# A change to a kernel

A Trainium2 kernel in Tile. Each change is traced through the code before it is run; then its result is given, and at the end why.

## The inputs

From the reference program:

~~~python
D_MODEL = 1024
BATCH = 1
SEQ = 512
DEPTH = 1
N_META = 16
SSM_WIDTH = D_MODEL // 2
SSM_GROUP = 16
SSM_GROUPS = SSM_WIDTH // SSM_GROUP
SSM_STATE = 64
MLSTM_WIDTH = D_MODEL // 2
MLSTM_HEADS = 4
MLSTM_HEAD_DIM = MLSTM_WIDTH // MLSTM_HEADS
MLSTM_CHUNK = 64
QK_CONV = 4
FFN_DIM = 2816
FFN_CONV = 3
NORM_EPS = 1e-6
PAD_LOG_INPUT_GATE = -1e4
IN_WIDTHS = (SSM_WIDTH, MLSTM_WIDTH, MLSTM_WIDTH, MLSTM_WIDTH, MLSTM_WIDTH, MLSTM_HEADS, MLSTM_HEADS, D_MODEL, D_MODEL)
IN_SPLITS = tuple(int(s) for s in np.cumsum(IN_WIDTHS)[:-1])
N_IN = int(sum(IN_WIDTHS))
HEAD_DIM = 64
N_HEADS = D_MODEL // HEAD_DIM
N_MOBA = N_HEADS // 4
N_FOX = (N_HEADS - N_MOBA) // 2
N_DIL = N_HEADS - N_MOBA - N_FOX
N_ALIBI = N_MOBA + N_DIL
MOBA_BLOCK = 256
MOBA_TOPK = 3
MOBA_QCHUNK = 32
FOX_QBLOCK = 128
DIL_PAIRS = ((128, 1), (512, 4), (2048, 16))
DIL_BLOCK = 128
D_FF = 4 * D_MODEL
QKV_COLS = 3 * D_MODEL
FOX_GATE_COLS = N_FOX * HEAD_DIM
W_MOBA = N_MOBA * HEAD_DIM
EPS = 1e-6
def setup_inputs(seed=0):
    out = dict(first_inputs(seed))
    for name, value in second_inputs(seed + 1).items():
        if name != "x":
            out[name + "_2"] = value
    return out
def setup_inputs(seed=0):
    import zlib
    import numpy as np
    out = dict(_drawn_inputs(seed))
    spreads = {}
    factors = {'g_mix_post': 3.292,
     'ssm_lambda_re': 8.0,
     'b_qk_conv': 4.444,
     'g_head_norm': 3.896,
     'g_ffn_pre': 3.214,
     'g_ffn_post': 4.757,
     'b_ffn_conv': 4.746,
     'attn_norm_2': 5.109,
     'b_forget_2': 3.489,
     'q_gain_2': 8.0,
     'k_gain_2': 8.0,
     'out_gain_2': 6.346,
     'mlp_norm_2': 4.356}
    for name, (base, spread) in spreads.items():
        noise = np.random.default_rng([zlib.crc32(name.encode()), seed]).standard_normal(out[name].shape)
        drawn = base * np.exp(spread * noise) if base else spread * noise
        out[name] = __import__('jax').numpy.asarray(drawn.astype(out[name].dtype))
    for name, factor in factors.items():
        out[name] = (out[name] * factor).astype(out[name].dtype)
    return out
~~~

## The kernel

This version passes the check below. Parts that the changes do not touch are left out, as marked.

~~~python
import math
from contextlib import ExitStack
import numpy as np
import concourse.bass as bass
import concourse.tile as tile
from concourse import mybir
from concourse._compat import with_exitstack
F = mybir.dt.float32
R = mybir.dt.float32r
I32 = mybir.dt.int32
AF = mybir.ActivationFunctionType
OP = mybir.AluOpType
PSUM = bass.MemoryType.PSUM
D = 1024
L = 528
S = 512
HF = 258
EPS = 1e-6
NEG = -1e30
G, NP, GH, NCH = 32, 64, 16, 66
VEC = {}
_n = 0
# ... lines 23 to 30 left out
NVEC = _n
def layout(i):
# ... lines 33 to 37 left out
    def cols(a):
        a = a.reshape(-1)
        return a.reshape(-1, 128).T
    vec = np.zeros((128, NVEC), f4)
    def put(name, a):
        b, e = VEC[name]
        vec[: a.shape[0], b : b + a.shape[1]] = a
# ... lines 45 to 64 left out
    cr, ci = (i[k][0].transpose(2, 0, 1) for k in ("ssm_c_re", "ssm_c_im"))
    o["ssm"] = np.stack([np.concatenate(p, axis=0).reshape(128, G * GH)
                         for p in ((br, bi), (bi, br), (cr, ci), (ci, cr))], axis=1)
    def tiles(w):
        k, m = w.shape
        return w.reshape(k // 128, 128, m // 128, 128).transpose(2, 1, 0, 3).reshape(m // 128, 128, k)
# ... lines 71 to 88 left out
    def tok(w):
        return w.reshape(8, 128, 256).transpose(1, 0, 2).reshape(128, 2048)
# ... lines 91 to 107 left out
OUT_SHAPE = (8, 128, S)
class Core:
    def __init__(self, tc, ctx, I, O, dbg=False):
        self.dbg = dbg
        self.wpx, self.wi = None, 0
        self.tc, self.nc, self.I, self.O, self.ctx = tc, tc.nc, I, O, ctx
        nc = tc.nc
        self.cp = ctx.enter_context(tc.tile_pool(name="const", bufs=1))
        self.wp = ctx.enter_context(tc.tile_pool(name="weights", bufs=2))
        self.xp = ctx.enter_context(tc.tile_pool(name="xn", bufs=1))
        self.sp = ctx.enter_context(tc.tile_pool(name="small", bufs=2))
        self.sp.tile([128, 8], F, name="pad", bufs=1)
        self.ones = self.cp.tile([128, 1], F, name="ones")
        nc.vector.memset(self.ones, 1.0)
        self.vec = self.cp.tile([128, NVEC], F, name="vec")
        nc.scalar.dma_start(self.vec, I["vec"])
        warm = self.cp.tile([128, 1], F, name="warm")
        nc.scalar.activation(warm, self.ones, AF.Square)
        self.idn = self.cp.tile([128, 128], F, name="idn")
# ... lines 127 to 129 left out
        self.xh = self.xp.tile([128, 8, L], R, name="xh")
        self.xl = self.xp.tile([128, 8, L], R, name="xl")
        self.x2h, self.x2l = (x.rearrange("p k n -> p (k n)")[:, : 8 * S].rearrange("p (k n) -> p k n", n=S)
                              for x in (self.xh, self.xl))
    def v(self, name, c=0, n=1, p=128):
        b = VEC[name][0]
        return self.vec[:p, b + c : b + c + n]
    def split_w(self, src, n, eng=None, parts=None):
        nc = self.nc
        self.wi += 1
        wp = self.wpx if self.wpx is not None and self.wi % 2 else self.wp
        raw = self.wp.tile([128, 1024], F, name="wr", tag="wr", bufs=3)
        dst = raw[:, :n]
        nc.sync.dma_start(dst if len(src.shape) == 2 else dst.rearrange("p (m k) -> p m k", m=src.shape[1]), src)
        hi, lo = parts or (wp.tile([128, 1024], R, name=nm, tag=nm, bufs=2) for nm in ("wh", "wl"))
        nc.scalar.copy(hi[:, :n], raw[:, :n])
        (eng or nc.vector).tensor_sub(lo[:, :n], raw[:, :n], hi[:, :n].bitcast(F))
        return hi.rearrange("p (k m) -> p k m", m=128), lo.rearrange("p (k m) -> p k m", m=128)
    def mm3(self, outs, w, kt, xh, xl, first=True, last=True, order=None):
        hi, lo = w
        order = order or range(kt)
        for k in order:
            for t, (a, x) in enumerate(((hi, xh), (hi, xl), (lo, xh))):
                for p, o in enumerate(outs):
                    self.mm = self.nc.tensor.matmul(o, a[:, k, :], x(k, p), start=first and k == order[0] and t == 0,
                                                    stop=last and k == order[-1] and t == 2)
    def rsqrt(self, v, n):
        nc, sp = self.nc, self.sp
        i = sp.tile([128, n], I32, name="rs_i", tag=f"rs_i{n}")
# ... lines 159 to 161 left out
        h = sp.tile([128, 2, n], F, name="rs_h", tag=f"rs_h{n}")
        a = sp.tile([128, n], F, name="rs_a", tag=f"rs_a{n}")
        for it, (p, q) in enumerate(((0.703952253, 2.38924456 * 0.703952253), (0.5 * 1.000000317, 1.5 * 1.000000317))):
# ... lines 165 to 167 left out
            y2 = sp.tile([128, n], F, name="rs_y", tag=f"rs_y{n}")
# ... lines 169 to 171 left out
    def tok_rstd(self, ps, acc, starts, scale=1.0 / D, spin=None):
        nc, n = self.nc, len(starts)
        for i, a in enumerate(acc):
            last = self.tok_sum(ps, a, starts, i == 0, i == len(acc) - 1)
            if spin is not None and spin[i]:
                self.spin(*spin[i], last)
        return self.tok_finish(ps, n, scale)
    def tok_sum(self, ps, a, starts, first, last):
        for j, s in enumerate(starts):
            ins = self.nc.tensor.matmul(ps[:, j : j + 1], a[:, s : s + 128], self.ones, start=first and j == 0,
                                        stop=last, skip_group_check=True)
        return ins
    def tok_finish(self, ps, n, scale=1.0 / D):
        nc = self.nc
        v = self.sp.tile([128, n], F, name="ms", tag=f"ms{n}")
        nc.vector.tensor_scalar(v, ps[:, :n], scale, EPS, op0=OP.mult, op1=OP.add)
        return self.rsqrt(v, n)
    def bcast_cols(self, cols, placed):
        for j, o in placed:
            ins = self.nc.tensor.transpose(o, cols[:, j : j + 1].to_broadcast([128, 128]), self.idn)
        return ins
    def spin(self, ps, n, after=None):
        with self.tc.issue_after(after.ins) if after is not None else ExitStack():
            for _ in range(n):
                self.nc.tensor.matmul(ps[:, :128], self.idn, self.idn, start=True, stop=True, skip_group_check=True)
    def exp_small(self, x, n):
        nc, sp = self.nc, self.sp
        def t(nm, d=F):
            return sp.tile([128, n], d, name=nm, tag=f"{nm}{n}", bufs=1)
# ... lines 201 to 217 left out
HEADTOK = (14, 270)
def mixer(c):
    nc, tc, I = c.nc, c.tc, c.I
    V, A, P = nc.vector, nc.scalar, nc.gpsimd
    xh, xl = c.xh, c.xl
    with ExitStack() as ctx:
        mp = ctx.enter_context(tc.tile_pool(name="mix", bufs=1))
        c.m4 = mp.tile([128, 128], F, name="m4")
        c.mB = mp.tile([16, 128], F, name="mB")
# ... lines 227 to 229 left out
        pd, pm = c.pd, c.pm
        def dense_ps():
            return pd.tile([128, 2, 512], F, name="d", tag="d")
        def misc():
            return pm.tile([128, 512], F, name="m", tag="m")
        hp = ctx.enter_context(tc.tile_pool(name="heads", bufs=1))
        dr = ctx.enter_context(tc.tile_pool(name="restack", bufs=2, space=bass.MemoryType.DRAM))
        fctx = ctx.enter_context(ExitStack())
        fs = fctx.enter_context(tc.tile_pool(name="front", bufs=1))
        ssm = Ssm(c, hp, fs, misc, dr)
        with tc.tile_pool(name="xin", bufs=7, side="right") as xi:
            xts = []
            wgh = Mlstm.gate_weights(c, hp)
            for k in range(8):
                xt = xi.tile([128, L], F, name="xt")
                nc.sync.dma_start(xt, I["hT"][k])
                if k == 7:
                    w0 = c.split_w(I["w1"][0], 1024)
# ... lines 248 to 252 left out
            for k in range(8):
                sq = xi.tile([128, L], F, name="sq", tag="sq" if k % 2 else f"acc{k}", bufs=2 if k % 2 else 1)
# ... lines 255 to 260 left out
        rstd = mp.tile([128, L], F, name="rstd")
        rst2 = mp.tile([128, 2, HF], F, name="rst2")
# ... lines 263 to 270 left out
        def proj_full(idx, w=None):
            w = w or c.split_w(I["w1"][idx], 1024)
            ps = dense_ps()
            c.mm3([ps[:, 0, :264], ps[:, 1, :264]], w, 8,
                  lambda k, p: xh[:, k, 264 * p : 264 * p + 264], lambda k, p: xl[:, k, 264 * p : 264 * p + 264])
            return ps
        def proj_part(src, n=1024, a=None, b=None):
            w = c.split_w(src, n)
            ps = dense_ps()
            if a is None:
                fa = lambda k, p: xh[:, k, HEADTOK[p] : HEADTOK[p] + HF]
                fb = lambda k, p: xl[:, k, HEADTOK[p] : HEADTOK[p] + HF]
            else:
                fa, fb = (lambda k, p: a[:, k, p]), (lambda k, p: b[:, k, p])
            c.mm3([ps[:, 0, :HF], ps[:, 1, :HF]], w, n // 128, fa, fb)
            return ps
        fs2 = fctx.enter_context(tc.tile_pool(name="front2", bufs=1))
        ssm.fs2 = fs2
        ml = Mlstm(c, hp, misc, rstd, proj_full, proj_part, rst2)
        ml.wgh = wgh
        ml.gates()
        ssm.load()
        coeffs, first, root = ssm.coeffs(), ml.proj(0), c.root
        for m in range(4):
            with tc.high_priority():
                w = c.split_w(I["w1"][m], 1024) if m else w0
            ps = proj_full(m, w)
            u = fs2.tile([128, 8, NCH], F, name="u", tag="sa", bufs=2)
            for p in range(2):
                V.tensor_tensor(u[:, ::-1, 33 * p : 33 * p + 33].rearrange("p j c -> p c j"),
                                ps[:, p, :264].rearrange("p (c j) -> p c j", j=8),
                                rstd[:, 264 * p : 264 * p + 264].rearrange("p (c j) -> p c j", j=8), op=OP.mult)
            ssm.load_u(m, u)
            with tc.issue_after(root.ins) if m else ExitStack():
                if m < 2:
                    next(coeffs, None)
        ssm.pads()
        for m in range(4):
            next(first, None)
            ssm.prep(m)
            if m:
                ssm.inputs(m - 1)
        ssm.inputs(3)
        ssm.recur()
        ssm.powers()
        first = ml.proj(1)
        ml.rows(fs2)
        for m in range(4):
            next(first, None)
            with tc.issue_after(ml.last.ins):
                ssm.ctable(m)
            with tc.issue_after(c.mm.ins):
                ssm.intra(m)
        for _ in first:
            pass
        fctx.close()
        bctx = ctx.enter_context(ExitStack())
        bp = bctx.enter_context(tc.tile_pool(name="yb", bufs=1))
        ybh = bp.tile([128, 4, 2, HF], R, name="ybh")
        ybl = bp.tile([128, 4, 2, HF], R, name="ybl")
        cctx = ctx.enter_context(ExitStack())
        ml.cp = cctx.enter_context(tc.tile_pool(name="core", bufs=1))
        ml.consts()
        gp = cctx.enter_context(tc.tile_pool(name="gates", bufs=1))
        yctx = ctx.enter_context(ExitStack())
        yp = yctx.enter_context(tc.tile_pool(name="ya", bufs=1, side="right"))
        ya = hp.tile([128, 2, 4, 2, HF], R, name="ya", tag="A17")
        yah, yal = ya[:, 0], ya[:, 1]
        mgh = hp.tile([128, 8, 2, HF], R, name="mgh", tag="B18")
        mgl = [None] * 8
        def glu():
            yas = yield from ssm.back(yp)
            for m in range(4):
                for p in range(2):
                    t = yas[:, m, HEADTOK[p] : HEADTOK[p] + HF]
                    A.copy(yah[:, m, p], t)
                    V.tensor_sub(yal[:, m, p], t, yah[:, m, p].bitcast(F))
            yield
            for m in range(4):
                ps = proj_part(I["wglu"][m], 512, yah, yal)
                sg = yp.tile([128, 2, HF], F, name="sg", tag="sg", bufs=2)
                A.activation(sg, ps[:, :, :HF], AF.Sigmoid)
# ... lines 353 to 356 left out
            for m in range(4):
                for p in range(2):
                    t = yas[:, m, HEADTOK[p] : HEADTOK[p] + HF]
                    A.copy(yah[:, m, p], t)
                    V.tensor_sub(yal[:, m, p], t, yah[:, m, p].bitcast(F))
        def merge(m):
            sig = []
            for j in range(2):
                ps = proj_part(I["w1"][20 + 2 * m + j])
                own = m == 0 or m == 1 and j == 0
                sg = (gp if own else hp).tile([128, 2, HF], F, name=f"sg{j}", tag=f"sig{m}{j}" if own else "sig",
                                              bufs=1 if own else 7)
                V.tensor_mul(sg, ps[:, :, :HF], rst2)
                A.activation(sg, sg, AF.Sigmoid)
                sig.append(sg)
            yield
            for j, (a, b) in enumerate(((yah, yal), (ybh, ybl))):
                ps = proj_part(I["wab"][m, j], 512, a, b)
                V.tensor_mul(sig[j], ps[:, :, :HF], sig[j])
            P.tensor_add(sig[0], sig[0], sig[1])
            A.copy(mgh[:, m], sig[0])
            mgl[m] = hp.tile([128, 2, HF], R, name="mgl", tag="qkv", bufs=11)
            V.tensor_sub(mgl[m], sig[0], mgh[:, m].bitcast(F))
        side = glu()
        weave([ml.core(0, ybh, ybl), ml.proj(2)])
        weave([ml.core(1, ybh, ybl), ml.proj(3)])
        pipe = [merge(m) for m in range(8)]
        weave([ml.core(2, ybh, ybl)], side, pipe[:2], limit=3, skip=1)
        weave([ml.core(3, ybh, ybl)], side, pipe[2:4])
        for _ in side:
            pass
        for m in range(9):
            if 3 < m < 8:
                next(pipe[m])
            if m:
                for _ in pipe[m - 1]:
                    pass
# ... lines 394 to 396 left out
        rp = c.ctx.enter_context(tc.tile_pool(name="resid", bufs=1, side="right"))
        c.x1 = y = rp.tile([128, 8, 2, HF], F, name="x1")
        rp.tile([128, 72], F, name="rpad")
        c.wpx = c.fctx.enter_context(tc.tile_pool(name="fweights", bufs=2, side="right"))
        op = ctx.enter_context(tc.tile_pool(name="merge", bufs=2))
# ... lines 402 to 411 left out
        for m in range(8):
            xr = op.tile([128, 2, HF], F, name="xr", tag="xr", bufs=4)
            for p in range(2):
                nc.sync.dma_start(xr[:, p], I["hT"][m][:, HEADTOK[p] : HEADTOK[p] + HF])
            t = op.tile([128, 2, HF], F, name="pt", tag="pt", bufs=2)
            for p, ps in enumerate((pa, pb)):
                V.scalar_tensor_tensor(t[:, p], y[:, m, p], c.v("g_mix_post", m), ps[:, 2 * p : 2 * p + HF],
                                       op0=OP.mult, op1=OP.mult)
# ... lines 420 to 428 left out
        with tc.high_priority():
            ffn_rstd = pre.finish(misc(), (0, 128, 256, 384, 388))
            rr = c.xp.tile([128, 2, HF], F, name="ffn_rstd", tag="rrow")
# ... lines 432 to 437 left out
    return rr
def weave(gens, side=None, once=(), limit=99, skip=0):
    live, once = list(gens), list(once)
    while live or once:
        for g in list(live):
            if next(g, live) is live:
                live.remove(g)
        skip -= 1
        if side is not None and limit > 0 and skip < 0:
            next(side, None)
            limit -= 1
        if once:
            next(once.pop(0))
class SumSq:
    def __init__(self, c, pool, n, count, eng=None, direct=1):
        self.c, self.pool, self.n, self.count, self.k, self.direct = c, pool, n, count, 0, direct
        self.eng = eng or c.nc.gpsimd
        self.parts = []
    def add(self, y, a=1):
        c = self.c
        if self.k == 0:
            sq = self.pool.tile([128, self.n], F, name="nacc", tag="nacc", bufs=1)
        elif self.direct > 1 and self.k >= self.count - self.direct:
            sq = self.pool.tile([128, self.n], F, name="ndir", tag="tab", bufs=3)
        else:
            sq = self.pool.tile([128, self.n], F, name="nsq", tag="nsq", bufs=2)
# ... lines 464 to 470 left out
    def __init__(self, c, pool, n, count=8, eng=None, direct=1):
        super().__init__(c, pool, n, count, eng, direct)
# ... lines 473 to 488 left out
    def __init__(self, c, pool, n, g, direct=1):
        super().__init__(c, pool, n, 8, direct=direct)
        self.g = g
    def part(self, k, x, a=slice(0, 2)):
        c, nc = self.c, self.c.nc
        if self.n == S:
            h, l = (t[:, k].rearrange("p (a b) -> p a b", a=2)[:, a] for t in (c.x2h, c.x2l))
        else:
            h, l = (t[:, k].rearrange("p (a b) -> p a b", a=2)[:, a, :HF] for t in (c.xh, c.xl))
        nc.scalar.activation(h, x[:, a], AF.Copy, scale=c.v(self.g, k))
        nc.vector.scalar_tensor_tensor(l, x[:, a], c.v(self.g, k), h.bitcast(F), op0=OP.mult, op1=OP.subtract)
    def split(self, k, x):
        self.part(k, x)
        self.add(x, 2)
    def finish(self, ps, starts):
        return self.c.tok_rstd(ps, self.parts, starts)
class Ssm:
    def __init__(self, c, pool, front, misc, dram):
        self.c, self.ss, self.misc, self.dr = c, front, misc, dram
        self.hp = pool
        ss = front
        self.rb = ss.tile([128, 2, G, GH], F, name="ssm_b", tag="t4", bufs=2)
        self.rc = ss.tile([128, 2, G, GH], F, name="ssm_c")
        self.CA = pool.tile([128, G, 9, GH], F, name="CA", tag="B18")
        self.X = pool.tile([128, 2, G, NCH], F, name="X", tag="A17")
        self.Yi = pool.tile([128, G, NCH], F, name="Yi")
        self.AR = pool.tile([128, 2, 2, G], F, name="AR")
        self.U, self.ws, self.tm = {}, {}, {}
    def pads(self):
        ss, dram = self.ss, self.dr
        z = ss.tile([GH, 8, 112], F, name="z", tag="t4", bufs=2)
        self.c.nc.vector.memset(z, 0.0)
        self.kd = []
        for i in range(4):
            kd = dram.tile([GH, 8, 240], F, name="kd", tag=f"kd{i}", bufs=1)
            self.c.nc.scalar.dma_start(kd[:, :, :112], z)
            self.kd.append(kd)
    def load(self):
        nc, I = self.c.nc, self.c.I
        nc.sync.dma_start(self.rb.rearrange("p a g h -> p a (g h)"), I["ssm"][:, 0:2])
        nc.sync.dma_start(self.rc.rearrange("p a g h -> p a (g h)"), I["ssm"][:, 2:4])
    def t32(self, nm, n=G, dt=F):
        return self.ss.tile([128, n], dt, name=nm, tag=f"sm{n}", bufs=13)
    def coeffs(self):
        c, nc, ss = self.c, self.c.nc, self.ss
        V, A = nc.vector, nc.scalar
# ... lines 535 to 558 left out
        pr = ss.tile([128, 9, G], F, name="pr")
        pi = ss.tile([128, 9, G], F, name="pi")
# ... lines 561 to 564 left out
        for lo, n in ((1, 1), (2, 2), (4, 4)):
# ... lines 566 to 569 left out
            m1 = ss.tile([128, 4, G], F, name="m1", tag="cm", bufs=2)
# ... lines 571 to 573 left out
            m2 = ss.tile([128, 4, G], F, name="m2", tag="cm", bufs=2)
# ... lines 575 to 595 left out
        self.BB1 = ss.tile([128, G, GH], F, name="BB1")
        self.BB2 = ss.tile([128, G, GH], F, name="BB2")
        m3 = ss.tile([128, G, GH], F, name="m3", tag="m34")
        def bc(x):
            return x.unsqueeze(2).to_broadcast([128, G, GH])
        rc = self.rc[:, 0].rearrange("p g h -> p (g h)")
        V.tensor_scalar_mul(rc, rc, sg)
# ... lines 603 to 605 left out
        m4 = ss.tile([128, G, GH], F, name="m4", tag="m34")
# ... lines 607 to 611 left out
        self.pis = ss.tile([128, 9, G], F, name="pis")
# ... lines 613 to 617 left out
    def powers(self):
        V = self.c.nc.vector
        self.pin = self.fs2.tile([128, 9, G], F, name="cpow", tag="ws", bufs=2)
        V.tensor_scalar_mul(self.pin.rearrange("p e g -> p (e g)"), self.pi.rearrange("p e g -> p (e g)"), -1.0)
    def table(self, eng, out, tmp, x1, x2, p1, p2, gs, e0, ne):
        n = 8
        shp = [128, n, ne, GH]
        def xb(x):
            return x[:, gs : gs + n].unsqueeze(2).to_broadcast(shp)
        def pb(p):
            return p[:, e0 : e0 + ne, gs : gs + n].rearrange("p e g -> p g e").unsqueeze(3).to_broadcast(shp)
        eng.tensor_tensor(tmp, xb(x2), pb(p2), op=OP.mult)
        eng.tensor_tensor(out, xb(x1), pb(p1), op=OP.mult)
        eng.tensor_tensor(out, out, tmp, op=OP.add)
    def load_u(self, m, u):
        nc = self.c.nc
        U = self.U[m] = self.hp.tile([128, 8, NCH], F, name="U", tag="qkv", bufs=11)
        ud = self.dr.tile([8, 128, NCH], F, name="ud", tag="ud")
        nc.scalar.dma_start(ud.rearrange("r p c -> p r c"), u)
        nc.scalar.dma_start(U.rearrange("p g c -> p (g c)"), ud.rearrange("r (h g) c -> (r h) (g c)", g=8))
    def prep(self, m):
        c, nc, ss, misc = self.c, self.c.nc, self.ss, self.misc
        V, A = nc.vector, nc.scalar
        gs = 8 * m
        wt = ss.tile([128, 8, 8, GH], F, name="wt", tag="t4", bufs=2)
        tmp = ss.tile([128, 8, 8, GH], F, name="tmp", tag="tt", bufs=1)
        self.table(V, wt, tmp, self.BB1, self.BB2, self.pr, self.pis, gs, 0, 8)
        self.kernel(m, wt)
        ws = self.fs2.tile([128, 8, 128], F, name="ws", tag="ws", bufs=2)
        for q in range(2):
            ps = misc()
            for j in range(4):
                nc.tensor.transpose(ps[:, 128 * j : 128 * j + 128],
                                    wt[:, 4 * q + j].rearrange("p e h -> p (e h)"), c.idn)
            A.copy(ws[:, 4 * q : 4 * q + 4].rearrange("p g m -> p (g m)"), ps)
        self.ws[m] = ws
    def inputs(self, m):
        c, nc, misc = self.c, self.c.nc, self.misc
        A = nc.scalar
        gs, U, ws = 8 * m, self.U[m], self.ws[m]
# ... lines 658 to 666 left out
    def ctable(self, m):
        tmp = self.ss.tile([128, 8, 9, GH], F, name="tmp", tag="t4", bufs=2)
        self.table(self.c.nc.vector, self.CA[:, 8 * m : 8 * m + 8], tmp, self.rc[:, 0], self.rc[:, 1], self.pr, self.pin,
                   8 * m, 0, 9)
    def kernel(self, m, wt):
        c, nc, misc = self.c, self.c.nc, self.misc
        V, A = nc.vector, nc.scalar
        gs = 8 * m
        kt = self.fs2.tile([128, 8, GH], F, name="kt", tag="kt", bufs=2)
        ps = misc()
        for j in range(8):
            nc.tensor.matmul(ps[:, GH * j : GH * j + GH], wt[:, j].rearrange("p e h -> p (e h)"),
                             self.rc[:, 0, gs + j], start=True, stop=True)
        A.copy(kt.rearrange("p g h -> p (g h)"), ps[:, : 8 * GH])
        dm = self.fs2.tile([GH, 8, GH], F, name="dm")
        V.tensor_mul(dm, c.idn[:GH, :GH].unsqueeze(1).to_broadcast([GH, 8, GH]),
                     c.v("d_t", gs, 8, GH).unsqueeze(2).to_broadcast([GH, 8, GH]))
        V.tensor_add(kt[:GH], kt[:GH], dm)
        kd = self.kd[m]
        nc.sync.dma_start(bass.AP(tensor=kd.tensor, offset=kd.offset + 112,
                                  ap=[[GH, 8], [1920, GH], [240, 8], [1, GH]]), kt)
        tm = self.tm[m] = self.fs2.tile([128, 8, 128], F, name="tm", tag="tm", bufs=4)
        nc.scalar.dma_start(tm, bass.AP(tensor=kd.tensor, offset=kd.offset,
                                        ap=[[16, 8], [1920, GH], [240, 8], [1, 128]]))
    def intra(self, m):
        nc, misc, A = self.c.nc, self.misc, self.c.nc.scalar
        gs, U, tm = 8 * m, self.U[m], self.tm.pop(m)
        for q in range(2):
            ps = misc()
            for j in range(4):
                nc.tensor.matmul(ps[:, NCH * j : NCH * j + NCH], tm[:, 4 * q + j], U[:, 4 * q + j],
                                 start=True, stop=True)
            A.copy(self.Yi[:, gs + 4 * q : gs + 4 * q + 4].rearrange("p g c -> p (g c)"), ps[:, : 4 * NCH])
    def recur(self):
        P, X = self.c.nc.gpsimd, self.X
        for k in range(1, NCH - 1):
            a = self.hp.tile([128, 2, 2, G], F, name="ra", tag="ra", bufs=2)
            b = self.hp.tile([128, 2, G], F, name="rb", tag="rb", bufs=2)
            P.tensor_tensor(a, self.AR, X[:, :, :, k - 1].unsqueeze(1).to_broadcast([128, 2, 2, G]), op=OP.mult)
            P.tensor_tensor(b, a[:, 0], a[:, 1, ::-1], op=OP.add)
            P.tensor_tensor(X[:, :, :, k], X[:, :, :, k], b, op=OP.add)
    def back(self, yp):
        c, nc, misc = self.c, self.c.nc, self.misc
        V, A = nc.vector, nc.scalar
        yas = yp.tile([128, 4, L], F, name="yas")
        for m in range(4):
            gs = 8 * m
            ys = yp.tile([128, 8, NCH], F, name="ys", tag="ys")
# ... lines 715 to 723 left out
            yt = yp.tile([128, 8, NCH], F, name="yt", tag="yt")
            yd = self.dr.tile([8, 128, NCH], F, name="yd", tag="ud")
# ... lines 726 to 731 left out
class Mlstm:
    TS = (0, 128, 256, 384, 400)
    SS = (0, 128, 256, 384, 512)
    PO = (0, 528, 928, 1200, 1344)
    def __init__(self, c, pool, misc, rstd, proj_full, proj_part, rst2):
        self.c, self.hd, self.misc, self.rstd, self.rst2 = c, pool, misc, rstd, rst2
        self.proj_full, self.proj_part = proj_full, proj_part
        self.ready = {}
    @staticmethod
    def gate_weights(c, hd):
        nc = c.nc
        V, A = nc.vector, nc.scalar
        raw = hd.tile([128, 8, 8], F, name="wgr")
        nc.scalar.dma_start(raw.rearrange("p k m -> p (k m)"), c.I["wg"])
        hi = c.wp.tile([128, 8, 128], R, name="wgh", tag="wh", bufs=2)
        V.memset(hi.bitcast(F), 0.0)
        for d, s in ((0, 4), (32, 0)):
            A.copy(hi[:, :, d : d + 4], raw[:, :, s : s + 4])
            V.tensor_sub(hi[:, :, 64 + d : 68 + d], raw[:, :, s : s + 4], hi[:, :, d : d + 4].bitcast(F))
        return hi
    def gates(self):
        c, nc, hd, misc = self.c, self.c.nc, self.hd, self.misc
        V, A, P = nc.vector, nc.scalar, nc.gpsimd
# ... lines 755 to 761 left out
        self.f = f = hd.tile([4, L], F, name="f", tag="qkv", bufs=11)
        self.li = li = hd.tile([4, L], F, name="li", tag="qkv", bufs=11)
# ... lines 764 to 769 left out
    def rows(self, fs2):
        c, nc, hd, misc = self.c, self.c.nc, self.hd, self.misc
        V, A, P = nc.vector, nc.scalar, nc.gpsimd
        def row(nm):
            return hd.tile([4, L], F, name=nm, tag="h2", bufs=3)
        f, li = (fs2.tile([4, L], F, name=nm, tag="sa", bufs=2) for nm in ("f2", "li2"))
        V.tensor_mul(f, self.f, self.rstd[0:4])
        V.tensor_mul(li, self.li, self.rstd[0:4])
        V.tensor_scalar_add(f, f, c.v("bg_f", 0, 1, 4))
        V.tensor_scalar_add(li, li, c.v("bg_i", 0, 1, 4))
        lf = c_log_sigmoid(c, row, f, L)
        B = hd.tile([4, L], F, name="B", tag="qkv", bufs=11)
        V.tensor_tensor_scan(B, lf, lf, 0.0, op0=OP.add, op1=OP.bypass)
        V.tensor_sub(li, li, B)
        cm = hd.tile([4, L], F, name="cm")
        V.tensor_tensor_scan(cm, li, li, 0.0, op0=OP.max, op1=OP.max)
        V.tensor_add(B, B, cm)
        V.tensor_scalar_mul(cm, cm, -1.0)
        self.nM = cm
        ps = misc()
        for i in range(5):
            s = self.SS[i]
            n = min(128, L - s)
            nc.tensor.transpose(ps[:n, 4 * i : 4 * i + 4], li[:, s : s + n], c.idn[:4, :4])
            t = self.TS[i]
            nc.tensor.transpose(ps[:, 32 + 4 * i : 36 + 4 * i], B[:, t : t + 128], c.idn[:4, :4])
        self.Ac = hd.tile([128, 5, 4], F, name="Ac")
        acf = self.Ac.rearrange("p i h -> p (i h)")
        A.copy(acf[:, :16], ps[:, :16])
        A.copy(acf[:16, 16:20], ps[:16, 16:20])
        self.em = hd.tile([128, 5, 4], F, name="em")
        A.activation(self.em.rearrange("p i h -> p (i h)"), ps[:, 32:52], AF.Exp, scale=-1.0)
    def consts(self):
        c, nc, cp = self.c, self.c.nc, self.cp
        self.Vt = cp.tile([128, 5, 132], F, name="Vt")
        nc.vector.memset(self.Vt[:, :, 128:129], 1.0)
        self.m4, self.mB = c.m4, c.mB
    def conv(self, ps, ch, out):
        c, nc, hd = self.c, self.c.nc, self.hd
        V, A, P = nc.vector, nc.scalar, nc.gpsimd
        cv = hd.tile([128, 3 + L], F, name="cv", tag="h2", bufs=3)
        V.memset(cv[:, :3], 0.0)
        self.last = V.tensor_mul(cv[:, 3:].rearrange("p (a b) -> p a b", a=2), ps[:, :, :264],
                                 self.rstd.rearrange("p (a b) -> p a b", a=2))
        y = hd.tile([128, L], F, name="cy", tag="h2", bufs=3)
        A.activation(y, cv[:, 3:], AF.Identity, scale=c.v("w_qk", 4 * ch + 3), bias=c.v("b_qk", ch))
        for i in (2, 1, 0):
            V.scalar_tensor_tensor(y, cv[:, i : i + L], c.v("w_qk", 4 * ch + i), y, op0=OP.mult, op1=OP.add)
        A.activation(out, y, AF.Silu)
    def proj(self, h):
        c, nc, hd = self.c, self.c.nc, self.hd
        V, A = nc.vector, nc.scalar
        q = hd.tile([128, L], F, name="q", tag="qkv", bufs=11)
        self.conv(self.proj_full(4 + 4 * h), h, q)
        yield
        k = hd.tile([128, L], F, name="k", tag="qkv", bufs=11)
        self.conv(self.proj_full(5 + 4 * h), 4 + h, k)
        yield
        ps = self.proj_full(6 + 4 * h)
        v = hd.tile([128, L], F, name="v", tag="qkv", bufs=11)
        self.last = V.tensor_mul(v.rearrange("p (a b) -> p a b", a=2), ps[:, :, :264],
                                 self.rstd.rearrange("p (a b) -> p a b", a=2))
        yield
        ps = self.proj_part(c.I["w1"][7 + 4 * h])
        sg = hd.tile([128, 2, HF], F, name="so", tag="sig", bufs=7)
        self.last = V.tensor_mul(sg, ps[:, :, :HF], self.rst2)
        A.activation(sg, sg, AF.Sigmoid)
        self.ready[h] = (q, k, v, sg)
    def core(self, h, ybh, ybl):
        c, nc, hd, cp, misc = self.c, self.c.nc, self.hd, self.cp, self.misc
        V, A = nc.vector, nc.scalar
# ... lines 841 to 848 left out
        nb = cp.tile([128, L], F, name="nb", tag="nb", bufs=1)
        nm = cp.tile([128, 640], F, name="nm", tag="nm", bufs=1)
# ... lines 851 to 860 left out
        Pt = cp.tile([128, 1472], F, name="Pt", tag="Pt", bufs=1)
        sc = 128.0 ** -0.5
        for i in range(5):
            s, t0 = self.SS[i], (128 * i if i < 4 else 400)
            n, w = min(128, L - s), L - t0
            d = cp.tile([128, L], F, name="dw", tag="dw", bufs=2)
# ... lines 867 to 886 left out
        msn = hd.tile([128, 5], F, name="msn", tag="c5", bufs=8)
        den = hd.tile([128, 5], F, name="den", tag="c5", bufs=8)
        hb = cp.tile([128, 5, 128], F, name="hb", tag="hb", bufs=1)
# ... lines 890 to 894 left out
        r = hd.tile([128, 5], F, name="rr", tag="c5", bufs=8)
# ... lines 896 to 898 left out
        w2 = hd.tile([128, 5], F, name="w2", tag="c5", bufs=8)
# ... lines 900 to 909 left out
        for o, j in ((pa[:, 0:128], 0), (pa[:, 128:256], 1), (pa[:, 256:384], 2), (pb[:, 0:128], 2),
                     (pb[:, 128:256], 3), (pb[:, 144:272], 4)):
            nc.tensor.transpose(o, hb[:, j], c.idn)
        for p, t in enumerate((pa, pb)):
            V.scalar_tensor_tensor(sg[:, p], t[:, 14:272], c.v("g_head", h), sg[:, p], op0=OP.mult, op1=OP.mult)
        A.copy(ybh[:, h], sg)
        V.tensor_sub(ybl[:, h], sg, ybh[:, h].bitcast(F))
def c_log_sigmoid(c, row, f, n):
    V, A = c.nc.vector, c.nc.scalar
    e, w = row("ls_e"), row("ls_w")
    V.scalar_tensor_tensor(e, f, -1.0, f, op0=OP.mult, op1=OP.min)
    A.activation(e, e, AF.Exp)
    V.tensor_scalar_add(w, e, 1.0)
    V.scalar_tensor_tensor(e, w, -1.0, e, op0=OP.add, op1=OP.subtract)
    A.activation(w, w, AF.Ln)
    V.tensor_sub(w, w, e)
    V.scalar_tensor_tensor(e, f, 0.0, w, op0=OP.min, op1=OP.subtract)
    return e
def res(c, m):
    return c.x1[:, m, :, 2:HF]
def res_update(c, pool, m, y, g, rs, pre):
    V, P = c.nc.vector, c.nc.gpsimd
    t = pool.tile([128, S], F, name="ru", tag="ru", bufs=2)
# ... lines 933 to 944 left out
def ffn_products(c, f):
    def half(x):
        return lambda k, p: x[:, k, 264 * p : 264 * p + HF]
    def inner(x):
        return lambda k, p: x[:, k].rearrange("p (a b) -> p a b", a=2)[:, :, 2:HF]
    w = c.split_w(c.I["wgu"][f, 0], 1024)
    g = c.pd.tile([128, 2, 512], F, name="fg", tag="d")
    c.mm3([g[:, 0, :HF], g[:, 1, :HF]], w, 8, half(c.xh), half(c.xl))
    w = c.split_w(c.I["wgu"][f, 1], 1024)
    u = c.pm.tile([128, 512], F, name="fm", tag="m")
    c.mm3([u.rearrange("p (a b) -> p a b", a=2)], w, 8, inner(c.xh), inner(c.xl))
    return g, u
def ffn(c, rr):
    nc, tc, I = c.nc, c.tc, c.I
    V, A, P = nc.vector, nc.scalar, nc.gpsimd
    xh, xl = c.xh, c.xl
    with ExitStack() as ctx:
        fp = ctx.enter_context(tc.tile_pool(name="ffn", bufs=2))
        pd, pm = c.pd, c.pm
        ah = fp.tile([128, 11, S], R, name="ah", bufs=1)
        al = fp.tile([128, 11, S], R, name="al", bufs=1)
        y = fp.tile([128, 8, S], F, name="fy", bufs=1)
        post = PostNorm(c, fp, S)
        for ch in range(2):
            for j in range(11):
# ... lines 970 to 975 left out
                gs = fp.tile([128, 2, HF], F, name="gs")
                V.tensor_mul(gs, ps[:, :, :HF], rr)
                a = fp.tile([128, 2, 256], F, name="ga")
# ... lines 979 to 983 left out
                t = fp.tile([128, 2, 256], F, name="gt")
# ... lines 985 to 989 left out
            for m in range(8):
                ps = pm.tile([128, 512], F, name="fm", tag="m")
# ... lines 992 to 1000 left out
        rs = pm.tile([128, 512], F, name="fm", tag="m")
        post.finish(pm.tile([128, 512], F, name="fm", tag="m"), [rs], spins=(4, 8, 10),
                    idle=pm.tile([128, 512], F, name="fm", tag="m"))
# ... lines 1004 to 1006 left out
        cols = pre.finish(pm.tile([128, 512], F, name="fm", tag="m"), (0, 128, 256, 384))
        keep_rstd(c, cols, pm.tile([128, 512], F, name="fm", tag="m"))
def keep_rstd(c, cols, ps):
    V, A = c.nc.vector, c.nc.scalar
    c.rcol = c.cp.tile([128, 4], F, name="rcol")
    c.rcol2 = c.cp.tile([128, 4], F, name="rcol2")
    V.tensor_copy(c.rcol, cols)
    V.tensor_mul(c.rcol2, cols, cols)
    c.rrow = c.xp.tile([128, S], F, name="rrow", tag="rrow")
    c.bcast_cols(cols, [(j, ps[:, 128 * j : 128 * j + 128]) for j in range(4)])
    A.copy(c.rrow, ps)
def attn(c):
    nc, tc, I = c.nc, c.tc, c.I
    V, A, P = nc.vector, nc.scalar, nc.gpsimd
    xh, xl = c.x2h, c.x2l
    with ExitStack() as ctx:
        ap = ctx.enter_context(tc.tile_pool(name="attn", bufs=2))
        pd = c.pd
        po_ = c.po
        pm = ctx.enter_context(tc.tile_pool(name="apm", bufs=2, space=PSUM))
        def dense():
            return pd.tile([128, 512], F, name="ad", tag="ad")
        def scores():
            return pm.tile([128, 512], F, name="as", tag="as", bufs=2)
        def turned():
            return pm.tile([128, 512], F, name="at", tag="at", bufs=2)
        oT = {}
        yh = ap.tile([128, 5, S], R, name="yh", bufs=1)
        yl = ap.tile([128, 5, S], R, name="yl", bufs=1)
        identb = ap.tile([128, 128], mybir.dt.bfloat16, name="identb", bufs=1)
        V.tensor_copy(identb, c.idn)
        maskb = ap.tile([128, 128], mybir.dt.bfloat16, name="maskb", bufs=1)
# ... lines 1039 to 1041 left out
        qg8 = ap.tile([128, 8], F, name="qg8", bufs=1)
        V.tensor_scalar_mul(qg8, c.v("q_gain", 0, 8), 0.125)
        dr = ctx.enter_context(tc.tile_pool(name="cumrow", bufs=1, space=bass.MemoryType.DRAM))
        def tokproj(src, pss):
            for kk in range(2):
                hi, lo = (x.rearrange("p k m -> p (k m)").rearrange("p (k m) -> p k m", m=256)
                          for x in c.split_w(src[:, 1024 * kk : 1024 * kk + 1024], 1024, None))
                for k4 in range(4):
                    k = 4 * kk + k4
                    for tt in range(4):
                        o = pss[tt // 2][:, 256 * (tt % 2) : 256 * (tt % 2) + 256]
                        for i, (x, w) in enumerate(((xh, hi), (xl, hi), (xh, lo))):
                            nc.tensor.matmul(o, x[:, k, 128 * tt : 128 * tt + 128], w[:, k4],
                                             start=k == 0 and i == 0 and tt % 2 == 0,
# ... lines 1056 to 1059 left out
        def values(ch):
            pss = [dense(), dense()]
            yield from tokproj(I["wqkv"][ch, 2], pss)
            vv = ap.tile([128, 4, 4, 2, 64], R, name="vv", tag="vv", bufs=2)
            for tt in range(4):
                p = pss[tt // 2][:, 256 * (tt % 2) : 256 * (tt % 2) + 256].rearrange("p (h d) -> p h d", d=64)
                A.activation(vv[:, tt, :, 0], p, AF.Copy, scale=c.rcol[:, tt : tt + 1])
                V.scalar_tensor_tensor(vv[:, tt, :, 1], p, c.rcol[:, tt : tt + 1], vv[:, tt, :, 0].bitcast(F),
                                       op0=OP.mult, op1=OP.subtract)
            vs[ch] = vv
            yield
        def qk(ch, s):
            pss = [dense(), dense()]
            yield from tokproj(I["wqkv"][ch, s], pss)
            ms = c.sp.tile([128, 16], F, name="qms", tag="qms")
            o = ap.tile([128, 4, 256], F, name="qn", tag="qn", bufs=3)
            for b in range(2):
                A.copy(o[:, 2 * b : 2 * b + 2].rearrange("p a b -> p (a b)"), pss[b])
                sq = ap.tile([128, S], F, name="sq", tag="nsq", bufs=2).rearrange("p (a b) -> p a b", b=64)
# ... lines 1079 to 1081 left out
            w = c.sp.tile([128, 16], F, name="qw", tag="qw")
# ... lines 1083 to 1094 left out
        def stacks(pair):
# ... lines 1096 to 1101 left out
            for e in range(2):
                me, ot = (slice(0, 64), slice(64, 128)) if e == 0 else (slice(64, 128), slice(0, 64))
                qs = ap.tile([128, S], R, name="qs", tag="qs", bufs=3)
                kh = ap.tile([128, S], R, name="kh", tag="kh", bufs=3)
                kl = ap.tile([128, S], R, name="kl", tag="kl", bufs=3)
# ... lines 1107 to 1119 left out
        def softmax(h):
            qs, kh, kl = st.pop(h)
            fox = 4 <= h < 10
            tab = ap.tile([128, S], F, name="tab", tag="tab", bufs=3)
            if fox:
                nc.sync.dma_start(tab, ncum[h - 4 : h - 3].to_broadcast([128, S]))
            else:
                nc.sync.dma_start(tab, I["tab"][h if h < 4 else h - 6])
            p = ap.tile([128, 1280], F, name="p", tag="p", bufs=3)
            mx = c.sp.tile([128, 4], F, name="mx", tag="mx")
            den = c.sp.tile([128, 4], F, name="den", tag="dn")
# ... lines 1131 to 1155 left out
        def mix(h):
            p = prob.pop(h)
            po = po_.tile([128, 512], F, name="ao", tag="ao")
            pair, e = divmod(h, 2)
            vv = vs[h // 4]
            for tiles_ in ((0,), (1, 3), (2,)):
# ... lines 1162 to 1166 left out
                ph = ap.tile([128, S], R, name="ph", tag="ph", bufs=2)
                first = tiles_ == (0,)
                pl = ap.tile([128, S], R, name="pl", tag="pl0" if first else "pl", bufs=1 if first else 2)
# ... lines 1170 to 1184 left out
            t = ap.tile([128, S], F, name="osum", tag="nsq", bufs=2)
            A.copy(t[r], po[f])
            if e == 0:
                oT[pair] = ap.tile([128, S], F, name="oT", tag="oT", bufs=3)
            V.tensor_add(oT[pair][r], po[r], t[r])
            yield
        def group(m):
            return (0, 2) if m < 2 else (2, 3) if m < 5 else (5, 3)
        def parts(b, n):
            if b == 2:
                return xh[:, b : b + n, :S], xl[:, b : b + n, :S]
            i = b and 2
            return yh[:, i : i + n], yl[:, i : i + n]
        norms, rows = {}, {}
        def finished(m):
# ... lines 1200 to 1205 left out
            if b == 2:
                t = ap.tile([128, S], F, name="og", tag="nsq", bufs=2)
# ... lines 1208 to 1213 left out
        def row(b):
            rs = norms.pop(b).finish(turned(), turned, 1.0 / (128 * group(b)[1]), (6 if b == 2 else 0, 0, 0))
            rows[b] = (c.xp.tile([128, S], F, name="orow", tag="rrow") if b == 2 else
                       ap.tile([128, S], F, name="orow", tag=f"orow{b}", bufs=1))
            A.copy(rows[b], rs)
        def out_weights(m, count, b):
            n = group(b)[1]
            w = c.split_w(I["wo2"][m : m + count, :, 128 * b : 128 * (b + n)].rearrange("m p k -> p m k"),
                          128 * n * count)
            return [[x[:, n * j : n * j + n] for x in w] for j in range(count)]
        def out_add(m, b, ps):
            t = ap.tile([128, S], F, name="ot", tag="ot", bufs=2)
            V.tensor_mul(t, ps, rows[b])
            (P if m % 2 or b != 2 else V).tensor_add(res(c, m), res(c, m), t.rearrange("p (a b) -> p a b", a=2))
        def out_parts(b, count, step):
            for m in range(8):
                if m % count == 0:
                    ws = out_weights(m, count, b)
                ps = dense()
                yield from slices(ps, ws[m % count], group(b)[1], *parts(b, group(b)[1]), step)
                out_add(m, b, ps)
                yield
        sig = {}
        def slices(ps, w, kt, a, b, step, order=None):
            hi, lo = w
            for i, k in enumerate(order or range(kt)):
                for t, (x, y) in enumerate(((hi, a), (hi, b), (lo, a))):
                    nc.tensor.matmul(ps, x[:, k], y[:, k, :S], start=i == 0 and t == 0, stop=i == kt - 1 and t == 2)
                if i % step == step - 1 and i < kt - 1:
                    yield
        gated = 0
        def gate(m):
            nonlocal gated
            ps = dense()
            yield from slices(ps, c.split_w(I["wgf"][m], 1024), 8, xh, xl, 2)
            sg = ap.tile([128, S], F, name="sgf", tag="sgf", bufs=3)
            V.tensor_mul(sg, ps, c.rrow)
            A.activation(sg, sg, AF.Sigmoid)
            sig[m] = sg
            gated += 1
            yield
        def forget():
            raw = ap.tile([128, 8, 6], F, name="wfr", bufs=1)
            nc.scalar.dma_start(raw.rearrange("p k m -> p (k m)"), I["wf"])
            hi = c.wp.tile([128, 8, 128], R, name="wfh", tag="wh", bufs=2)
# ... lines 1259 to 1265 left out
            def row(nm):
                return ap.tile([6, S], F, name=nm, tag="sgf", bufs=3)
# ... lines 1268 to 1276 left out
            d = dr.tile([6, S], F, name="ncum")
# ... lines 1278 to 1282 left out
        def fillers():
            nonlocal ncum
            yield from values(0)
            ncum = forget()
            yield
            for g in (qk(3, 0), qk(3, 1), values(3), qk(2, 0), qk(2, 1), values(2), qk(1, 0), qk(1, 1), values(1),
                      gate(0), gate(1), gate(2)):
                yield from g
            yield from out_parts(0, 4, 2)
            yield from out_parts(5, 2, 2)
        fill = fillers()
        def run(g):
            if g is not None:
                next(g, None)
# ... lines 1297 to 1323 left out
        for _ in fill:
            pass
        pre = PreNorm(c, ap, S, "mlp_norm", 0)
        def last_products(m):
            if m % 2 == 0:
                ws[:] = out_weights(m, 2, 2)
            ps = scores() if m in (3, 4) else dense()
            for _ in slices(ps, ws[m % 2], 3, *parts(2, 3), 99, (0, 2, 1)):
                pass
            return ps
# ... lines 1334 to 1344 left out
        early = [[ap.tile([128, 1280], R, name="wj", tag="p", bufs=3) for _ in range(2)]]
        pss = [dense() for _ in range(3)] + [po_.tile([128, 512], F, name="ao", tag="ao")]
# ... lines 1347 to 1350 left out
def up_product(c, j, ps, parts=None):
    w = c.split_w(c.I["wup"][j], 1024, parts=parts and [x[:, :1024] for x in parts])
    c.mm3([ps], w, 8, lambda k, p: c.x2h[:, k], lambda k, p: c.x2l[:, k], order=(0, 1, 5, 6, 7, 2, 3, 4))
    return ps
def mlp(c):
    nc, tc, I = c.nc, c.tc, c.I
    V, A, P = nc.vector, nc.scalar, nc.gpsimd
    xh, xl = c.xh, c.xl
    with ExitStack() as ctx:
        fp = ctx.enter_context(tc.tile_pool(name="mlp", bufs=3))
        c.wpx, c.wi = ctx.enter_context(tc.tile_pool(name="mweights", bufs=2)), 0
        pm = ctx.enter_context(tc.tile_pool(name="mpd", bufs=4, space=PSUM))
        count = iter(range(1000))
        def dense():
            i = next(count) % 8
            pool, nm = (pm, "mp") if i < 4 else (c.pd, "ad") if i < 7 else (c.po, "ao")
            return pool.tile([128, 512], F, name=nm, tag=nm)
        ah = fp.tile([128, 16, S], R, name="mah", bufs=1)
        al = fp.tile([128, 16, S], R, name="mal", bufs=1)
        for ch in range(2):
            for j in range(16):
# ... lines 1372 to 1376 left out
                t = fp.tile([128, S], F, name="mt")
# ... lines 1378 to 1381 left out
            for m in range(8):
# ... lines 1383 to 1387 left out
                for b, e in pieces:
# ... lines 1389 to 1391 left out
                    if ch == 1:
                        t = fp.tile([128, S], F, name="mo")
# ... lines 1394 to 1400 left out
def build(ctx, tc, I, O, dbg=False, stages=3):
    c = Core(tc, ctx, I, O, dbg)
    with ExitStack() as c.fctx:
        c.pd = c.fctx.enter_context(tc.tile_pool(name="pd", bufs=2, space=PSUM))
        c.pm = c.fctx.enter_context(tc.tile_pool(name="pm", bufs=4, space=PSUM))
# ... lines 1406 to 1412 left out
    with tc.tile_pool(name="apd", bufs=3, space=PSUM) as c.pd, tc.tile_pool(name="apo", bufs=1, space=PSUM) as c.po:
        attn(c)
        mlp(c)
def kernel(**inputs):
    import concourse.bacc as bacc
    from concourse.bass_utils import run_bass_kernel_spmd
    arrays = layout(inputs)
    nc = bacc.Bacc("TRN2", target_bir_lowering=False, num_devices=1, dynamic_dma_scratch_size=1024)
    I = {k: nc.dram_tensor(f"in_{k}_dram", v.shape, F, kind="ExternalInput").ap() for k, v in arrays.items()}
    O = {"out": nc.dram_tensor("out_0_dram", OUT_SHAPE, F, kind="ExternalOutput").ap()}
    with tile.TileContext(nc, schedule_with_timeline_sim=True) as tc:
        build(tc, I, O)
    r = run_bass_kernel_spmd(nc, [{f"in_{k}_dram": v for k, v in arrays.items()}], core_ids=[0])
    got = r.results[0]["out_0_dram"]
    return np.ascontiguousarray(got.reshape(D, S).T)[None]
~~~

## The check

Each version is built for the chip and then run in the instruction-level simulator with its race detector on. The run must end, and the outputs must be finite and agree with the reference within bounds. A version can fail by a data race, a semaphore race, a deadlock, NaN or inf, wrong values, a read of memory that it has not written, or a refusal by the build. The simulator fills memory that was never written with NaN and refuses most reads of bytes that still belong to an earlier tile. Tile gives a tile its slot at its first write; tiles of one tag take their slots in the order in which the code first writes them, while other ready work may be reordered; a deadlock over slots is found when the kernel is built. The race detector takes semaphore waits and drains, with what follows from them, as order. Queue order serves between TensorE's matmuls and transposes, except in the row-tile case below; on another engine it does not order a compute instruction's write after an earlier compute instruction's read, whatever the distance. It also counts as data races, when nothing orders them, two engines on one PSUM bank and 32-partition quadrant, reads included; two matmuls from different row tiles of one tiling mode into one bank and quadrant; and two Pool instructions in which different Q7 cores both read or both write the same 16 partitions, the cores being counted from each operand's start partition. A wait on an engine's compute instruction covers its earlier compute instructions. Most reads of SBUF or PSUM bytes last written under another tensor's name are refused, padding included.

## Change 1, to the kernel above

~~~diff
--- before.py
+++ after.py
@@ -315,8 +315,11 @@
         ssm.powers()
         first = ml.proj(1)
         ml.rows(fs2)
+        ssm.spread(0)
         for m in range(4):
             next(first, None)
+            if m < 3:
+                ssm.spread(m + 1)
             with tc.issue_after(ml.last.ins):
                 ssm.ctable(m)
             with tc.issue_after(c.mm.ins):
@@ -369,8 +372,8 @@
                 V.tensor_mul(sg, ps[:, :, :HF], rst2)
                 A.activation(sg, sg, AF.Sigmoid)
                 sig.append(sg)
-            yield
-            for j, (a, b) in enumerate(((yah, yal), (ybh, ybl))):
+            for j, a, b in ((1, ybh, ybl), (0, yah, yal)):
+                yield
                 ps = proj_part(I["wab"][m, j], 512, a, b)
                 V.tensor_mul(sig[j], ps[:, :, :HF], sig[j])
             P.tensor_add(sig[0], sig[0], sig[1])
@@ -381,16 +384,21 @@
         weave([ml.core(0, ybh, ybl), ml.proj(2)])
         weave([ml.core(1, ybh, ybl), ml.proj(3)])
         pipe = [merge(m) for m in range(8)]
-        weave([ml.core(2, ybh, ybl)], side, pipe[:2], limit=3, skip=1)
+        weave([ml.core(2, ybh, ybl)], side, pipe[:2], limit=2, skip=2)
         weave([ml.core(3, ybh, ybl)], side, pipe[2:4])
+        for m in range(4):
+            next(pipe[m])
+            next(side, None)
+        next(pipe[4])
         for _ in side:
             pass
-        for m in range(9):
-            if 3 < m < 8:
+        for m in range(8):
+            if m > 3:
                 next(pipe[m])
-            if m:
-                for _ in pipe[m - 1]:
-                    pass
+            for _ in pipe[m]:
+                pass
+            if 1 < m < 5:
+                next(pipe[m + 3])
         yctx.close()
         cctx.close()
         bctx.close()
@@ -634,7 +642,7 @@
         U = self.U[m] = self.hp.tile([128, 8, NCH], F, name="U", tag="qkv", bufs=11)
         ud = self.dr.tile([8, 128, NCH], F, name="ud", tag="ud")
         nc.scalar.dma_start(ud.rearrange("r p c -> p r c"), u)
-        nc.scalar.dma_start(U.rearrange("p g c -> p (g c)"), ud.rearrange("r (h g) c -> (r h) (g c)", g=8))
+        nc.sync.dma_start(U.rearrange("p g c -> p (g c)"), ud.rearrange("r (h g) c -> (r h) (g c)", g=8))
     def prep(self, m):
         c, nc, ss, misc = self.c, self.c.nc, self.ss, self.misc
         V, A = nc.vector, nc.scalar
@@ -685,9 +693,11 @@
         kd = self.kd[m]
         nc.sync.dma_start(bass.AP(tensor=kd.tensor, offset=kd.offset + 112,
                                   ap=[[GH, 8], [1920, GH], [240, 8], [1, GH]]), kt)
+    def spread(self, m):
+        kd = self.kd[m]
         tm = self.tm[m] = self.fs2.tile([128, 8, 128], F, name="tm", tag="tm", bufs=4)
-        nc.scalar.dma_start(tm, bass.AP(tensor=kd.tensor, offset=kd.offset,
-                                        ap=[[16, 8], [1920, GH], [240, 8], [1, 128]]))
+        self.c.nc.sync.dma_start(tm, bass.AP(tensor=kd.tensor, offset=kd.offset,
+                                           ap=[[16, 8], [1920, GH], [240, 8], [1, 128]]))
     def intra(self, m):
         nc, misc, A = self.c.nc, self.misc, self.c.nc.scalar
         gs, U, tm = 8 * m, self.U[m], self.tm.pop(m)
~~~

### Trace

1. Hunks in order.
 a. Front loop: `ssm.spread(0)` after `ml.rows(fs2)`, and `ssm.spread(m + 1)` for m < 3 after `next(first, None)`. Touches DRAM `kd`, tag "tm".
 b. `merge`: one yield becomes one before each product, and j = 1 (`ybh`) comes before j = 0 (`yah`).
 c. Weave 3 uses limit=2, skip=2. A new loop steps `pipe[0..3]` with `side`, then `pipe[4]`; the final loop is rewritten. Touches tags "sig", "qkv", "d", "wr"/"wh"/"wl".
 d. `load_u`: the load of U moves from the scalar queue to the sync queue.
 e. `kernel` loses the tm load, which becomes `spread` on the sync queue.

2. Is each `tm[m]` made before `intra(m)` pops it? `spread(0)` runs before the loop. Trip 0 makes tm[1] and then intra(0) pops tm[0]. Trip 2 makes tm[3] and pops tm[2]. Trip 3 makes none and pops tm[3]. Each key exists once when popped.

3. Is `kd[m]` complete before `spread(m)` reads it? `pads` writes columns 0..111 of each 240-wide row. `kernel` writes from 112: [GH,8] gives 16e and [1,GH] gives h, so 112..239. The read takes 16a + 0..127, topping out at 112 + 127 = 239. Row steps 1920 = 8·240 and 240 match on both sides. All four `prep` calls precede `spread(0)` in the code. The write is still a DMA and the read another DMA of the same tensor, now perhaps both on sync. The Trainium skill says that two DMAs on one queue are not ordered and that the completion semaphore is needed. Is a same-queue pair left without a wait? The pair goes through Tile's access tracking, which makes DMA waits itself; the written range is described with `kd.tensor` exactly as it was, so the dependency is visible to it. DMA completion is tracked apart from the issuing sequencer. No manual semaphore disappeared with the hunk.

4. Space and slots for "tm": 8·128·4 = 4096 bytes per slot, bufs=4, four tiles, unchanged. Each is a first use of a slot, so no wait on another tile of that tag arises. `fs2` is open until `fctx.close()`, after the loop. `kernel` still defines all names it uses; `spread` uses `self.c.nc`, `self.fs2` and `self.kd`, all set earlier.

5. `load_u` on sync. ud is written by scalar from u and read by sync into U. Could sync block on U while holding back weights that u needs? U(m) needs only `w[m]`, whose DMA is earlier in dependency order. Later weights need "wr" slots freed by the scalar copy and the vector subtract, neither of which needs U. No cycle. Operands are SBUF and DRAM, no cast, legal on that queue.

6. Generator steps of `merge`. First next: both sigmoid tiles. Second: the j = 1 product. Third: the j = 0 product, sum, mgh, mgl, end. Weaves 3 and 4 take the first next of pipe[0..3]. The new loop takes the second next of 0..3, then `next(pipe[4])` is its first. In the final loop, m=0..3 run out their third step. After m=2, pipe[5] starts; after m=3, pipe[6]; after m=4, pipe[7]. For m=4..7, `next(pipe[m])` is the second step and the for runs the third. No bare next meets an exhausted generator, and all eight finish.

7. Does a second step read something unwritten? It reads `ybh`/`ybl`, all four heads. Weave 4 ends only when core(3) has left `live`, so head 3's `A.copy(ybh[:, h], sg)` is already in the code. In the third step `yah`/`yal` are read after `for _ in side: pass`, so after glu's last rewrite. An early read of the pre-glu ya would have given wrong values; the j reordering is what avoids it.

8. "sig" has 7 slots. First writes: so0..so3, m1j1, m2 (two), m3 (two), m4 (two), and so on. m0's two and m1j0 live in `gp`. At `next(pipe[4])` the cores have read so0..so3, so the live ones are 1+2+2 = 5, plus 2 = 7. It fits exactly. Then m=1 frees one: 6. m=2 frees two: 4, and pipe[5] makes 6. m=3: 4, then pipe[6] gives 6. m=4: 4, then pipe[7] gives 6. m=5,6,7 drain. The count never reaches 8, and no release of an earlier tile stands behind a blocked first write.

9. Other tags. mgl in "qkv" (11) is first written in steps after side, in order 0..7, when the q, k, v of the heads are done: 8 live at most. `ya` shares "A17" with X and `mgh` shares "B18" with CA. mgh's first write is still in a third step, after back has finished with CA. No new write to ya is added. "d" has 2 slots; each `proj_part` result is read by its own multiply before the next yield in `merge`. Whether glu holds a "d" tile over a yield lies partly in left-out lines; its printed proj is consumed by the next activation.

10. Weave 3 timing. Old: side in rounds 2, 3, 4. New: rounds 3, 4. Side is one step later entering weave 4. Could back's misc tiles (4 banks) collide with those held by core? The yields of `back` and `core` are left out, so that count cannot be formed. Side was already woven into successive rounds of both cores, and the extra `next(side, None)` calls come after the cores are gone, next to merge steps that use only "d". The printed lines show no failure.

11. `yctx.close()` and `cctx.close()` come after the final loop, so `gp` and `yp` tiles outlive their reads. The sum `sig[0] + sig[1]` is unchanged, and each product still goes into its own sig[j], so no rounding changes. The `wab[m, j]` index goes with its operand pair.

12. Weighing: the riskiest places are the exact 7 of 7 in "sig" at `next(pipe[4])`, closed by core(3) having consumed so3 and by pipe[1]'s release before pipe[5]; and the read of `kd` on the queue that wrote it, closed by Tile's tracked DMA dependency. The unseen PSUM holding in core and back leaves a small deadlock chance. The forecast is a pass.

Verdict before the run: it passes the check (chance of passing: 88 in 100).

### Result

The version passed the check. It also gave the right result on a Trainium2 chip.

## Why change 1 passed

A near version deadlocked:

~~~text
DeadlockException: Deadlock detected!
Tile sg0_3797 (needed by I-3798, InstTensorTensor from kernel.py::372) is waiting for a slot of tag 'sig' of pool 'heads' (bufs=7); all of that tag's slots are held by sg0_2996, sg0_3147, sg0_3645, sg1_2779, sg1_3054, sg1_3205, sg1_3703.
Tile d_3864 (needed by I-3865, InstMatmult from kernel.py::154) is waiting for a slot of tag 'd' (without tag= or offset=, a tile's tag is its name) of pool 'pd' (bufs=2); all of that tag's slots are held by d_3748, d_3806.
[cut]
~~~

From that version to this one:

~~~diff
--- before.py
+++ after.py
@@ -394,10 +394,10 @@
             pass
         for m in range(8):
-            if 0 < m < 4:
-                next(pipe[m + 4])
             if m > 3:
                 next(pipe[m])
             for _ in pipe[m]:
                 pass
+            if 1 < m < 5:
+                next(pipe[m + 3])
         yctx.close()
         cctx.close()
~~~

The tight place is tag `sig` of pool `heads`, `bufs=7`. After `next(pipe[4])` seven tiles are held: one of merge 1 (its j = 0 tile and both of merge 0 are in `gp`) and two each of merges 2, 3 and 4. Draining merge 0 frees none of them. In this version merge 1 drains to 6 and merge 2 to 4, and only then does `if 1 < m < 5:` run `next(pipe[m + 3])`, which brings the count to 6. Merges 6 and 7 repeat 4 to 6.

The near version ran `if 0 < m < 4: next(pipe[m + 4])` before draining `pipe[m]`. At m = 1 merge 5 asked for a slot with all seven held. The message agrees: three `sg0` and four `sg1` holders, with `sg0_3797` waiting. Likely `d_3748` and `d_3806` are merge 5's two gate products, unread because `V.tensor_mul(sg, ps[:, :, :HF], rst2)` has no `sg`. Likely `d_3864` is merge 1's last product, needed before its `P.tensor_add` can release `sig`. That closes the cycle.

The deciding rule is the one stated under the check: tiles of one tag are first written in the order in which the code writes them, so enough drains must be written ahead of the new pair.

The trace in hindsight. The forecast was right. Step 8 decided it, and its counts 7, 6, 4, 6 recount correctly. Step 12 is incomplete in "by pipe[1]'s release before pipe[5]": that leaves 6, and two more tiles would make 8 of 7; the drain of `pipe[2]` is what keeps the count within 7. Step 10's "merge steps that use only "d"" holds for PSUM, which is what that step weighs; in SBUF `proj_part` also takes `wr`, `wh` and `wl` through `split_w`. Step 9 checked `d` alone and did not see that its release depends on a `sig` slot. Steps 9 and 10 left doubts on unseen lines of `glu`, `back` and `core`; the passing build settles that no slot deadlock arises there. The check and chip results also met no fault from the `kd` read of step 3.

To carry over. When generator steps that take tiles of a shared tag are started earlier, count the held slots at each start against `bufs`. Check that enough releasing steps are written before it, including the PSUM tiles those releases need.
